# Two transformer layers: attention with convolution, routed experts, forget-gated attention, MLP

A Trainium2 kernel in Tile, and a series of changes to it. Each change is traced through the code, then its result is given.

The kernel runs two layers over 512 rows of width 1024, held as four 128-row blocks in xrow. Projection weights arrive through Stream objects: the sync queue loads a raw unit, ScalarE copies its rounded high half, a subtraction forms the low half, and mm3 multiplies with three matmuls per product. The first layer ends with 13 expert passes, each of which after the first combines the previous pass's Cr and yb into xrow, and a runtime branch, taken when `above > CAP`, handles experts with more rows than the passes hold for them. The second layer normalizes xrow, transposes it into xh and xl through PSUM banks, and feeds its projections from ws2. Tiles share 23 slots of tag "w", 6 of tag "h" and 8 PSUM banks; instructions are traced under `tc.manual_schedule()`, and semaphores follow from the tiles each instruction reads and writes.

## The inputs

The reference program's inputs, by name, type and shape:

~~~text
x: float32 [1, 512, 1024]
c: float32 [1, 1024]
ctx: float32 [1, 256, 1024]
c_ctx: float32 [1024]
w_mod: float32 [1, 1024, 6144]
b_mod: float32 [1, 6144]
norm_mix: float32 [1, 1024]
w_in: float32 [1, 1024, 4608]
rpb: float32 [1, 8, 15, 31]
w_att_out: float32 [1, 512, 1024]
conv_w: float32 [1, 31, 512]
conv_b: float32 [1, 512]
conv_ln_g: float32 [1, 512]
conv_ln_b: float32 [1, 512]
w_conv_out: float32 [1, 512, 1024]
w_o: float32 [1, 1024, 1024]
norm_ffn: float32 [1, 1024]
w_router_group: float32 [1, 1024, 4]
b_router_group: float32 [1, 4]
w_router_expert: float32 [1, 1024, 32]
b_router_expert: float32 [1, 32]
w_exp_gate: float32 [1, 32, 1024, 512]
w_exp_up: float32 [1, 32, 1024, 512]
w_exp_down: float32 [1, 32, 512, 1024]
final_norm: float32 [1024]
w_in_2: float32 [1, 1024, 2056]
b_f_2: float32 [1, 8]
pool_w_2: float32 [1, 4, 128, 128]
pool_scale_2: float32 [1, 512]
w_out_2: float32 [1, 1024, 1024]
ln1_g_2: float32 [1, 1024]
ln1_b_2: float32 [1, 1024]
w_mlp1_2: float32 [1, 1024, 4096]
w_mlp2_2: float32 [1, 4096, 1024]
ln2_g_2: float32 [1, 1024]
ln2_b_2: float32 [1, 1024]
~~~

## The kernel

This version passes the check below. Parts that the changes do not touch are left out, as marked.

~~~python
from contextlib import ExitStack
import numpy as np
import concourse.bass as bass
import concourse.tile as tile
from concourse import mybir
from concourse._compat import with_exitstack
F32 = mybir.dt.float32
F32R = mybir.dt.float32r
BF = mybir.dt.bfloat16
I32 = mybir.dt.int32
AF = mybir.ActivationFunctionType
ALU = mybir.AluOpType
AX = mybir.AxisListType
PSUM = bass.MemoryType.PSUM
P = 128
T = 512
D = 1024
KD = D // P
NT = T // P
CTX = 256
HD = 64
FE = 512
NE = 32
NFIX = 4
N_OF = [64] * 4 + [96] + [64] * 14 + [32] * 13
CAP = 64
PASSES = [(0, 1), (2, 3), (20, 21, 22, 23), (5, 6), (7, 8), (24, 25, 26, 27), (9, 10), (11, 12), (4, 19), (13, 14),
          (15, 16), (17, 18), (28, 29, 30, 31)]
N_POOL = 15
N_FT, N_DK, N_R1, N_R2 = 4, 2, 11, 2
IN_H = [f"{nm}{n}" for nm in ("k_", "q_", "u_") for n in range(4)] + [f"m1{f}" for f in range(2, 32)]
N_HALF, N_LAST = 2, 4
MOD_PE = range(4, 8)
N_EARLY, N_PRE = 7, 16
N_KQ, N_V, N_C, N_A, N_M, N_MR, N_G, N_AO = 4, 1, 9, 7, 13, 2, 4, 1
WROW = 8
GRID = 64
NEG = -1e30
ALPHA = float(2.0 ** 0.25)
TAPS = 31
HALO = 15
NW = 23
NH = 6
V_NORM, V_BSH, V_BSC = 0, 8, 16
V_CONVB, V_LNG, V_LNB, V_POOLS = 24, 28, 32, 36
V_C, V_CC, V_CONVW, V_BF = 40, 48, 56, 180
# ... lines 47 to 49 left out
def unit_table():
    one, two = [], []
    def cols(at, nm, w, n0, n=P):
        at.append((nm, (KD, n), [(w, 0, KD, n0, n)]))
    def add(at, nm, w, n0, ns):
        for n in ns:
            cols(at, f"{nm}{n}", w, n0 + P * n)
    cols(one, "g0", "w_in", 2048, 256)
    cols(one, "a0", "w_in", 1536, 256)
    for n in (2, 3):
        add(one, "g", "w_in", 2048, (n,))
        add(one, "a", "w_in", 1536, (n,))
    add(one, "k", "w_in", 512, (0, 1))
    add(one, "q", "w_in", 0, (0, 1))
    for n in range(4):
        one.append((f"v{n}", (2, 512), [("w_in", 2 * n, 2, 1024, 512)]))
    add(one, "k", "w_in", 512, (2, 3))
    add(one, "q", "w_in", 0, (2, 3))
    for n in range(8):
        add(one, "ga", "w_in", 2560, (n,))
        add(one, "gb", "w_in", 3584, (n,))
    for n in range(8):
        one.append((f"ao{n}", (KD, P), [("w_att_out", 0, 4, P * n, P), ("w_conv_out", 0, 4, P * n, P)]))
    for hf in range(2):
        for g in range(2):
            one.append((f"wo{hf}{g}", (4, 512), [("w_o", 4 * g, 4, 512 * hf, 512)]))
    add(two, "k_", "w_in_2", 1024, (0, 1))
    add(two, "q_", "w_in_2", 512, (0, 1))
    for n in range(4):
        two.append((f"v{n}", (2, 512), [("w_in_2", 2 * n, 2, 1536, 512)]))
    add(two, "k_", "w_in_2", 1024, (2,))
    add(two, "q_", "w_in_2", 512, (2,))
    add(two, "u_", "w_in_2", 0, (3,))
    add(two, "k_", "w_in_2", 1024, (3,))
    add(two, "q_", "w_in_2", 512, (3,))
    add(two, "u_", "w_in_2", 0, (2, 1, 0))
    for hf in range(2):
        for g in (1, 0):
            two.append((f"wo{hf}{g}", (4, 512), [("w_out_2", 4 * g, 4, 512 * hf, 512)]))
    add(two, "m1", "w_mlp1_2", 0, range(32))
    for i in range(16):
        two.append((f"m2{i}", (2, D), [("w_mlp2_2", 2 * i, 2, 0, D)]))
    return one, two
def _window(j):
    return (max(2 * j - 1, 0) * 64, min(2 * j + 3, 8) * 64)
class Stream:
    def __init__(self, units, src, load, split, load_ahead, split_ahead):
        self.load, self.split = load, split
        self.la, self.sa = load_ahead, split_ahead
# ... lines 99 to 105 left out
    def loads(self, upto):
        while self.nl < min(upto, len(self.items)):
            self.raw[self.nl] = self.load(*self.items[self.nl])
            self.nl += 1
    def splits(self, upto):
        while self.ns < min(upto, len(self.items)):
            name, shape, _ = self.items[self.ns]
            self.done[name], low = self.split(name, shape, self.raw.pop(self.ns))
            self.low.extend(low)
            self.ns += 1
    def finish(self):
        while self.low:
            self.low.pop(0)()
    def use(self, name):
        assert self.items[self.nu][0] == name
        self.ahead()
        self.finish()
        self.nu += 1
        return self.done.pop(name)
    def ahead(self):
        self.loads(self.nu + 1 + self.sa)
        self.splits(self.nu + 1 + self.sa)
        self.loads(self.nu + 1 + self.la)
@with_exitstack
def body(ctx, tc, a, out, dbg=None):
    nc = tc.nc
    cpool = ctx.enter_context(tc.tile_pool(name="const", bufs=1))
    wpool = ctx.enter_context(tc.tile_pool(name="w", bufs=NW))
    hpool = ctx.enter_context(tc.tile_pool(name="h", bufs=NH))
    spool = ctx.enter_context(tc.tile_pool(name="small", bufs=4))
    pp = ctx.enter_context(tc.tile_pool(name="ps", bufs=8, space=PSUM))
    dpool = ctx.enter_context(tc.tile_pool(name="dram", bufs=1, space=bass.MemoryType.DRAM))
    def slot(shape, name, dt=F32):
        return wpool.tile([P] + list(shape), dt, name=name, tag="w")
    def hslot(shape, name, dt=F32):
        return hpool.tile([P] + list(shape), dt, name=name, tag="h")
    def const(shape, name, dt=F32):
        return cpool.tile([P] + list(shape), dt, name=name)
    def bank(name, shape=(512,), parts=P):
        return pp.tile([parts] + list(shape), F32, name=name, tag="ps")
    def small(shape, name, dt=F32, bufs=None):
        return spool.tile([P] + list(shape), dt, name=name, tag=name, bufs=bufs)
    def tap(name, ap):
        if dbg is not None and name in dbg:
            nc.gpsimd.dma_start(dbg[name], ap)
    mm = nc.tensor.matmul
    tr = nc.tensor.transpose
    V, S, G = nc.vector, nc.scalar, nc.gpsimd
    ld = nc.sync.dma_start
    def copy(engine, dst, src):
        if engine is S:
            S.activation(dst, src, AF.Copy)
        else:
            V.tensor_copy(dst, src)
    def split(src, hi, lo, engine=None):
        copy(engine or S, hi, src)
        V.tensor_tensor(lo, src, hi, op=ALU.subtract)
    def mm3(o, lh, ll, rh, rl, start, stop):
        mm(o, lh, rh, start=start, stop=False, skip_group_check=True)
        mm(o, lh, rl, start=False, stop=False, skip_group_check=True)
        mm(o, ll, rh, start=False, stop=stop, skip_group_check=True)
    def rsqrt(r, v, shape):
        i = small(shape, f"rs_i{shape[0]}", I32, bufs=2)
        t = small(shape, f"rs_t{shape[0]}", bufs=2)
        V.tensor_scalar(i, v.bitcast(I32), 1, None, op0=ALU.logical_shift_right)
        V.tensor_scalar(r.bitcast(I32), i, -1.0, 1597463007.0, op0=ALU.mult, op1=ALU.add)
        for _ in rsqrt_steps(r, v, t):
            pass
    def rsqrt_steps(r, v, t):
        for _ in range(3):
            V.tensor_tensor(t, r, r, op=ALU.mult)
            yield
            V.scalar_tensor_tensor(t, t, -0.5, v, op0=ALU.mult, op1=ALU.mult)
            yield
            V.scalar_tensor_tensor(r, t, 1.5, r, op0=ALU.add, op1=ALU.mult)
            yield
    def rsqrt1(r, v, factor):
        i, t, y = small([1], "rs_i", I32, bufs=4), small([1], "rs_t", bufs=4), small([1], "rs_y", bufs=4)
        V.tensor_scalar(i, v.bitcast(I32), 1, None, op0=ALU.logical_shift_right)
        yield
        V.tensor_scalar(y.bitcast(I32), i, -1.0, 1597463007.0, op0=ALU.mult, op1=ALU.add)
        yield
        for c in (3.0, 12.0, 768.0):
            V.scalar_tensor_tensor(t, y, v, y, op0=ALU.mult, op1=ALU.mult)
            yield
            V.scalar_tensor_tensor(y, t, c, y, op0=ALU.subtract, op1=ALU.mult)
            yield
        V.tensor_scalar(r, y, factor / -8192.0, None, op0=ALU.mult)
    def in_turn(gens, rounds=1000):
        while gens and rounds:
            rounds -= 1
            for g in list(gens):
                if next(g, gens) is gens:
                    gens.remove(g)
    def row_scale(r, ss, eps, n):
        V.tensor_scalar(ss, ss, 1.0 / D, eps, op0=ALU.mult, op1=ALU.add)
        rsqrt(r, ss, [n])
    def load_unit(name, shape, src):
        raw = (hslot if np.prod(shape) <= 1024 else slot)(shape, name + "r")
        ld(raw, src)
        return raw
    def split_unit(name, shape, raw):
        if np.prod(shape) <= 1024 and name in IN_H:
            hi, lo, n = hslot(shape, name + "h", F32R), hslot(shape, name + "l", F32R), shape[0]
        elif np.prod(shape) <= 1024:
            both, n = slot([2] + list(shape), name + "p", F32R), shape[0]
            hi, lo = both[:, 0], both[:, 1]
        else:
            hi, lo, n = slot(shape, name + "h", F32R), slot(shape, name + "l", F32R), shape[0] // 2
        low = []
        for i in range(0, shape[0], n):
            z = slice(i, i + n)
            copy(S, hi[:, z], raw[:, z])
            low.append(lambda E=V, z=z: E.tensor_tensor(lo[:, z], raw[:, z], hi[:, z], op=ALU.subtract))
        return (hi, lo), low
    units1, units2 = unit_table()
    ws = Stream(units1, a["stream1"], load_unit, split_unit, 2, 1)
    ctx.enter_context(tc.manual_schedule())
    vec = const([NV], "vec")
    ld(vec, a["vec"])
    cst = const([NC_], "cst")
    ld(cst, a["cst"])
    ident = cst[:, C_ID:C_ID + P]
    def load_x(nm):
        xt = [slot([2, D], f"{nm}{i}") for i in range(2)]
        for i in range(2):
            ld(xt[i], a["x_rows"][i])
        return [xt[t // 2][:, t % 2, :] for t in range(NT)]
    xrow = load_x("x")
    def load_mod(ch, half):
        t = slot([4, 512], f"wmod{ch}_{half}")
        ld(t, a["w_mod"][ch, half])
        return t
    wm = {}
    for ch in (0, 2):
        wm[ch] = [load_mod(ch, half) for half in range(2)]
    ws.loads(4)
    for ch in (1, 3):
        wm[ch] = [load_mod(ch, half) for half in range(2)]
    ct_ = slot([2, D], "ctx")
    ld(ct_, a["ctx_rows"])
    sil = const([KD, 32], "sil")
    V.memset(sil, 0.0)
    th = small([16], "th", bufs=1)
    S.activation(th, vec[:, V_C:V_C + 16], AF.Tanh, scale=0.5)
    V.tensor_scalar(th, th, 1.0, 0.5, op0=ALU.add, op1=ALU.mult)
    V.tensor_tensor(sil[:, :, 0], th[:, 0:8], vec[:, V_C:V_C + 8], op=ALU.mult)
    V.tensor_tensor(sil[:, :, 1], th[:, 8:16], vec[:, V_CC:V_CC + 8], op=ALU.mult)
    cw = const([4, TAPS], "cw")
    V.tensor_scalar(cw.rearrange("p a b -> p (a b)"), vec[:, V_CONVW:V_CONVW + 4 * TAPS], 0.5, None, op0=ALU.mult)
    ones_r = const([P], "ones_r", F32R)
    V.tensor_copy(ones_r, cst[:, C_ONE:C_ONE + P])
    ss = const([8], "ss")
    rstd = const([8], "rstd")
# ... lines 260 to 262 left out
    def norm_rows(rws, c0):
        n = len(rws)
        for i, r in enumerate(rws):
            if i % 2:
                V.scalar_tensor_tensor(tmp[:, 1], r, 1.0, r, op0=ALU.mult, op1=ALU.mult,
                                       accum_out=ss[:, c0 + i:c0 + i + 1])
            else:
                S.activation(tmp[:, 0], r, AF.Square, accum_out=ss[:, c0 + i:c0 + i + 1])
        row_scale(rstd[:, c0:c0 + n], ss[:, c0:c0 + n], 1e-6, n)
        for i, r in enumerate(rws):
            V.tensor_scalar(r, r, rstd[:, c0 + i:c0 + i + 1], None, op0=ALU.mult)
    def tr_rows(rws, c0, dst):
        for i, xn in enumerate(rws):
            for g in range(2):
                ps = bank(f"xtr{c0 + i}_{g}", (4, P))
# ... lines 278 to 280 left out
    mcol, A1, pcol = {}, {}, {}
    def mod_cols(ch, between=lambda: None):
        half, n = ch % 2, ch // 2
        if half not in pcol:
# ... lines 285 to 292 left out
        for b in range(4):
            mm(pcol[half][:, n, b, :], m[:, b * P:(b + 1) * P], cst[:, C_SEL2:C_SEL2 + 2], start=True, stop=True,
               skip_group_check=True)
    def mod_done(half):
        mcol[half] = const([2, 4, 2], f"mcol{half}")
        for n in range(2):
# ... lines 299 to 313 left out
    hT_l = [slot([4, T], f"hTl{g}", F32R) for g in range(2)]
    def modulated(half):
        hs = [tmp2[:, k // 2, 512 * (k % 2):512 * (k % 2) + 512] for k in range(4)]
        for k in range(6):
# ... lines 318 to 325 left out
    def HT(k, sl=slice(None)):
        return hT_h[k // 4][:, k % 4, sl], hT_l[k // 4][:, k % 4, sl]
# ... lines 328 to 334 left out
    ws.finish()
    def proj_cols(w, c, ps, ks=range(KD), ctxs=False):
        for k in ks:
            lh, ll = w[0][:, k, c * P:(c + 1) * P], w[1][:, k, c * P:(c + 1) * P]
            rh, rl = (hc[0][:, k, :], hc[1][:, k, :]) if ctxs else HT(k)
            mm3(ps, lh, ll, rh, rl, k == 0, k == KD - 1)
    def seq(ap):
        return ap.rearrange("p (r h c) -> p h r c", r=8, h=8)
    def blk(ap):
        return ap.rearrange("p (h r c) -> p h r c", h=8, r=8)
# ... lines 345 to 360 left out
    def conv_run(n):
        while n and conv:
            if next(conv[0], 0) == 0:
                conv.pop(0)
            else:
                n -= 1
    def glu(i, pg, pa):
        s_ = tmp[:, i % 2, 512:1024]
        S.activation(s_, pg, AF.Tanh, scale=0.5)
        V.scalar_tensor_tensor(s_, s_, 1.0, pa, op0=ALU.add, op1=ALU.mult)
        S.activation(seq(u[:, i, :]), blk(s_), AF.Copy)
        conv.append(conv_steps(i))
# ... lines 373 to 375 left out
    def glu_01(ks):
        for n in range(2):
            for k in ks:
                for c in range(2):
                    proj_cols(wg_a[n], c, pss[2 * c + n], (k,))
# ... lines 381 to 399 left out
    def ends():
        for g in range(2):
            for z, src in enumerate((hT_h[g], hT_l[g])):
                for e in range(2):
                    copy(S, hE[:, z, 4 * g:4 * g + 4, 64 * e:64 * e + 64], src[:, :, 448 * e:448 * e + 64])
# ... lines 405 to 432 left out
    def q_proj(i):
        w = ws.use(f"q{i}")
        ps = bank(f"q{i}")
        proj_cols(w, 0, ps)
        S.activation(qT[:, i, :], ps, AF.Copy, scale=0.125)
        yield
    def chain(gens):
        for g in gens:
            yield from g
# ... lines 442 to 514 left out
    def AT(k):
        return ats[k // 2][:, 0, k % 2, :], ats[k // 2][:, 1, k % 2, :]
    biases = {}
    def load_bias(hp):
        biases[hp] = slot([2, NBIAS], f"bias{hp}")
        ld(biases[hp], a["bias"][hp])
# ... lines 521 to 568 left out
    def s_done(hp, ps):
        split(ps, *AT(hp))
# ... lines 571 to 573 left out
    def CV(k):
        return cv[0][:, k, :], cv[1][:, k, :]
# ... lines 576 to 611 left out
    mod_w = {}
    def mod_load(n, half):
        if n < len(mod_todo):
            nm, c = mod_todo[n]
            mod_w[n, half] = load_mod(mod_of[nm] + c, half)
    def mod_rows(n):
        nm, c = mod_todo[n]
        ch = mod_of[nm] + c
        if n == 0:
            mod_load(0, 0)
            mod_load(0, 1)
        cs = slice(512 * c, 512 * c + 512)
        t = slot([4, 512], f"mr{ch}")
        acc = t[:, 0]
        ld(t[:, 3], a["b_mod"][:, ch * 512:ch * 512 + 512].to_broadcast([P, 512]))
        if nm == "sc2" and c == 1:
            nf = slot([D], "nf")
            ld(nf, a["norm_ffn"].to_broadcast([P, D]))
        yield
        if n in MOD_PE:
            pm = bank(f"mp{ch}")
            for k in range(KD):
                mm(pm[32 * (k % 4):32 * (k % 4) + 32], sil[:, k, :], mod_w[n, k // 4][:, k % 4, :],
                   start=(k < 4), stop=(k >= 4), tile_position=(0, 32 * (k % 4)), skip_group_check=True)
                if k % 4 == 3:
                    del mod_w[n, k // 4]
                    mod_load(n + 1, k // 4)
            copy(S, acc, pm)
            yield
            ps = bank(f"mb{ch}")
            mm(ps, cst[:, C_SELB:C_SELB + P], acc, start=True, stop=True)
        else:
            for k in range(KD):
                src = mod_w[n, k // 4][:, k % 4, :]
                if k == 0:
                    V.tensor_scalar(acc, src, sil[:, k, 0:1], None, op0=ALU.mult)
                else:
                    V.scalar_tensor_tensor(acc, src, sil[:, k, 0:1], acc, op0=ALU.mult, op1=ALU.add)
                if k % 4 == 3:
                    del mod_w[n, k // 4]
                    mod_load(n + 1, k // 4)
                if k % 2:
                    yield
            t2 = hslot([2, 512], f"mt{ch}", F32R)
            split(acc, t2[:, 0], t2[:, 1], V)
            yield
            yield
            ps = bank(f"mb{ch}")
            mm(ps, ones_r, t2[:, 0], start=True, stop=False)
            mm(ps, ones_r, t2[:, 1], start=False, stop=True)
        V.tensor_tensor(bc[nm][:, cs], ps, t[:, 3], op=ALU.add)
        if c == 1:
            if nm in ("g1", "g2"):
                V.tensor_scalar(bc[nm], bc[nm], 0.5, None, op0=ALU.mult)
            if nm == "sc2":
                V.scalar_tensor_tensor(bc[nm], bc[nm], 1.0, nf, op0=ALU.add, op1=ALU.mult)
        yield
    modr = chain(mod_rows(n) for n in range(len(mod_todo)))
    def mod_run(n):
        for _ in range(n):
            if next(modr, 0) == 0:
                return
    sgs = [None] * 4
    def gate_proj(i):
        if i % 2 == 0:
            sgs[i // 2] = slot([4, T], f"sg{i // 2}")
        for z, nm in enumerate(("ga", "gb")):
            w = ws.use(f"{nm}{i}")
            ps = bank(f"{nm}{i}")
            proj_cols(w, 0, ps)
            S.activation(sgs[i // 2][:, 2 * z + i % 2, :], ps, AF.Tanh, scale=0.5)
            yield
    fill = chain([k_proj(2), k_proj(3), q_proj(2), q_proj(3)] + [gate_proj(i) for i in range(6)])
    def s_work(n):
# ... lines 686 to 688 left out
        elif n == N_C:
            conv_run(200)
            tap("conv", cacc)
        elif n < N_C + 5:
            conv_ln(n - N_C - 1)
# ... lines 694 to 696 left out
    for _ in fill:
        mod_run(4)
    tap("kT", kT); tap("qT", qT)
    if dbg is not None and "att" in dbg:
        o = slot((4, T), "dbga")
        for z in range(4):
# ... lines 703 to 708 left out
    def ZT(k, sl=slice(None)):
        return tuple(zts[k // 2][:, n + k % 2, sl] for n in (0, 2))
    for i in range(8):
        if i == 6:
            xrow = load_x("xr")
        sg, c = sgs[i // 2], i % 2
        if c == 0:
# ... lines 716 to 741 left out
    LE, LG = const([NT, 32], "LE"), const([NT, 4], "LG")
# ... lines 743 to 756 left out
    def b_logits():
        for k in range(KD):
            mm(pbl, bT[:, k * P:(k + 1) * P], wr[:, k, :], start=(k == 0), stop=(k == KD - 1))
        V.tensor_tensor(blr, pbl, br, op=ALU.add)
# ... lines 761 to 776 left out
    def out_tr(t, hf):
        ps = bank(f"xT{t}{hf}")
        for b in range(4):
            tr(ps[:, b * P:(b + 1) * P], xrow[t][:, (4 * hf + b) * P:(4 * hf + b + 1) * P], ident)
        copy(S, ops[t, hf][1][:, 1], ps)
    def out_lg(t, hf):
        r = ops.pop((t, hf))[1]
        for k in range(4):
            mm(lgs[:, t], r[:, 1, k * P:(k + 1) * P], wrA[:, 4 * hf + k, :], start=(t + hf + k == 0),
               stop=(hf + k == 4), skip_group_check=True)
    def out_scale(t):
        r = rs2[:, t:t + 1]
        V.tensor_scalar(ss2[:, 0, t:t + 1], ss2[:, 0, t:t + 1], ss2[:, 1, t:t + 1], D * 1e-6, op0=ALU.add, op1=ALU.add)
        yield
        yield from rsqrt1(r, ss2[:, 0, t:t + 1], 32.0)
    def out_logits(t):
        r = rs2[:, t:t + 1]
        V.scalar_tensor_tensor(LE[:, t], lgs[:, t, 0:32], r, blr[:, 0:32], op0=ALU.mult, op1=ALU.add)
        V.scalar_tensor_tensor(LG[:, t], lgs[:, t, 32:36], r, blr[:, 32:36], op0=ALU.mult, op1=ALU.add)
# ... lines 796 to 805 left out
    X = const([11, 32], "X")
# ... lines 807 to 809 left out
    def over(ap, n):
        return ap.unsqueeze(1).to_broadcast([P, NT, n])
    class Route:
        def __init__(self, t0, t1):
            self.t0, self.t1, self.n = t0, t1, t1 - t0
            self.buf, self.at = hslot([1024], f"rtmp{t0}"), 0
        def tile(self, w):
            c = self.at
            self.at += self.n * w
            return self.buf[:, c:c + self.n * w]
        def b(self, ap, m):
            return ap.unsqueeze(2).to_broadcast([P, ap.shape[1], m])
        def rows(self, ap):
            return ap.unsqueeze(1)
        def first(self, oh, val, top, m):
# ... lines 825 to 831 left out
            idx = self.tile(j // self.n)
# ... lines 833 to 836 left out
        def choose(self):
# ... lines 838 to 840 left out
            self.gm, self.m1, self.m2 = self.tile(1), self.tile(4), self.tile(4)
            self.goh, self.o1, self.o2, em = self.tile(4), self.tile(32), self.tile(32), self.tile(32)
# ... lines 843 to 866 left out
        def rank(self):
            ts = slice(self.t0, self.t1)
            V.scalar_tensor_tensor(rank[:, ts, :], prk[:, ts, :], 1.0, asb[:, ts, :], op0=ALU.add, op1=ALU.mult)
        def gates(self):
# ... lines 871 to 873 left out
            eg, gs, d, den = self.tile(4), self.tile(1), self.tile(4), self.tile(4)
# ... lines 875 to 902 left out
    def load_experts(n):
        for _ in range(min(n, len(wq))):
            p, nm, hf = wq.pop(0)
            if p not in e_at:
                e_at[p] = p if p < NFIX else nc.sync.value_load(permi[0:1, p:p + 1], min_val=0, max_val=NE - 1)
            t = slot([2, D] if nm == "d" else [4, FE], f"w{nm}{p}{hf}")
            expert_half(t, nm, hf, e_at[p])
            we[p, nm, hf] = t
# ... lines 911 to 965 left out
    def col_of(i):
        ps_ = PASSES[i]
        return slice(ps_[0], ps_[-1] + 1, ps_[1] - ps_[0])
    def places(quad, ts=range(NT)):
        for t in ts:
            for h in range(min(2, len(PASSES) - 2 * quad)):
                for c0, w, c in parts(2 * quad + h):
                    m = c.stop - c.start
                    V.tensor_tensor(Dq[:, t, P * h + c0:P * h + c0 + m * w].rearrange("p (m w) -> p m w", m=m),
                                    cst[:, C_IOTA + 1:C_IOTA + 1 + w].unsqueeze(1).to_broadcast([P, m, w]),
                                    rank[:, t, c].unsqueeze(2).to_broadcast([P, m, w]), op=ALU.is_equal)
    def dispatch(quad, ts=range(NT), pss=None, ks=range(KD)):
        for k in ks:
            if k % 2 == 0 and ts[0] == 0:
# ... lines 980 to 989 left out
    def h2_cols(dst, ps, k):
        if k % 2:
            V.tensor_scalar(dst[:, k, :], ps, ABc[:, 0, k:k + 1], ABc[:, 1, k:k + 1], op0=ALU.mult, op1=ALU.add)
        else:
            S.activation(dst[:, k, :], ps, AF.Identity, scale=ABc[:, 0, k:k + 1], bias=ABc[:, 1, k:k + 1])
    def swiglu(pG, pU, act, t_):
        S.activation(t_, pG, AF.Tanh, scale=0.5)
        V.scalar_tensor_tensor(t_, t_, 1.0, pG, op0=ALU.add, op1=ALU.mult)
        V.tensor_tensor(act, t_, pU, op=ALU.mult)
    def transposed(act, aT, nm):
        pa = bank(f"pa{nm}")
        for k in range(4):
            tr(pa[:, k * P:(k + 1) * P], act[:, k * P:(k + 1) * P], ident)
        copy(S, aT, pa)
    def scale_y(ps, gsl, y, cs, yf):
        V.scalar_tensor_tensor(yf, ps, gsl, bc["g2"][:, cs], op0=ALU.mult, op1=ALU.mult)
        split(yf, y[0][:, cs], y[1][:, cs])
    def combine(C, y, nm, t, hf):
        cs = slice(512 * hf, 512 * hf + 512)
        ps = bank(f"pf{nm}{t}{hf}")
        mm(ps, C[:, t * P:(t + 1) * P], y[0][:, cs], start=True, stop=False)
        mm(ps, C[:, t * P:(t + 1) * P], y[1][:, cs], start=False, stop=True)
        V.tensor_tensor(xrow[t][:, cs], xrow[t][:, cs], ps, op=ALU.add)
# ... lines 1013 to 1015 left out
    for hf in range(2):
        for t in range(NT):
# ... lines 1018 to 1033 left out
            if t < 3:
# ... lines 1035 to 1039 left out
                if t == 2:
                    rts[0].ranks()
                    rts[0].rank()
                    in_turn(steps, N_R1)
                    places(0, (0,))
                    yr = y_rows(2, 1)
                    next(yr)
                else:
                    in_turn(steps)
            else:
                load_experts(N_PRE - N_EARLY)
                out_tr(3, 1)
                in_turn(steps + [yr])
                rts[1].ranks()
                dispatch(0, (0,), px, range(4, KD))
# ... lines 1055 to 1059 left out
                places(0, (1,))
                in_turn([sc])
            tap(f"xmid{t}", xrow[t])
    out_lg(3, 1)
    dispatch(0, (1,), px)
# ... lines 1065 to 1067 left out
    next(yr)
    in_turn([rb.choose()])
    rb.ranks()
    rb.rank()
# ... lines 1072 to 1074 left out
    next(order)
    dispatch(0, (2,), px)
    dispatch(0, (3,), px)
    for r_ in (rts[0], rts[1], rb):
        r_.gates()
    tap("gate", gate); tap("rank", rank)
    def products(ps, lhs, rhs, i, start, stop):
        w = min(N_OF[p] for p in PASSES[i])
        c = 0
        for p in PASSES[i]:
            for c in range(c, c + N_OF[p], w):
                mm(ps[c:c + w], lhs[:, c:c + w], rhs(p), start=start, stop=stop, skip_group_check=True)
            c += w
    last = len(PASSES) - 1
    for i, ps_ in enumerate(PASSES):
        if i == 2:
            above = nc.values_load(most[0:1, 0:1], min_val=0, max_val=T)
        quad, pr_ = divmod(i, 2)
        nw = len(ps_)
        pG, pU = bank(f"pG{i}"), bank(f"pU{i}")
        for nm, ps in (("g", pG), ("u", pU)):
            for hf in range(2):
                for kk in range(4):
                    k = 4 * hf + kk
                    products(ps, xT[:, k, 128 * pr_:128 * pr_ + 128], lambda p: we[p, nm, hf][:, kk, :], i,
                             k == 0, k == KD - 1)
                if i == 0 and (nm, hf) in (("g", 1), ("u", 0)):
                    next(order)
                load_experts(nw)
        act, t_, aT = mt
        swiglu(pG, pU, act, t_)
        pgs, pC = bank(f"pgs{i}", (4,)), bank(f"pC{i}")
        for t in range(NT):
            d_ = Dq[:, t, P * pr_:P * pr_ + P].bitcast(F32)
            mm(pgs[:, 0:nw], d_, gate[:, t, col_of(i)], start=(t == 0), stop=(t == NT - 1))
            tr(pC[:, t * P:(t + 1) * P], d_, ident)
        nxt = pr_ == 1 and i < last
        if nxt:
            places(quad + 1)
        if i:
            for th_ in halves:
                combine(Cr, yb, i, *th_)
        gsl = small([1], "gsl", bufs=2)
        c = 0
        for s, p in enumerate(ps_):
            V.tensor_copy(gsl[c:c + N_OF[p]], pgs[c:c + N_OF[p], s:s + 1])
            c += N_OF[p]
        copy(S, Cr, pC)
        transposed(act, aT, i)
        if nxt:
            dispatch(quad + 1, pss={})
        pys = [bank(f"py{i}{hf}") for hf in range(2)]
        for hf, k in [(hf, k) for hf in range(2) for k in range(4)] if i < last else [
                (hf, k) for k2 in (0, 2) for hf in range(2) for k in (k2, k2 + 1)]:
            cs = slice(512 * hf, 512 * hf + 512)
            products(pys[hf], aT[:, k * P:(k + 1) * P], lambda p: we[p, "d", k // 2][:, k % 2, cs], i, k == 0, k == 3)
            if k == 3:
                scale_y(pys[hf], gsl, yb, cs, mt[hf])
        for p in ps_:
            for nm in "gud":
                for hf in range(2):
                    del we[p, nm, hf]
        load_experts(2 * nw)
    with tc.If(above > CAP):
        om = slot([2048], "om")
        fl_ = om[:, 0:512].rearrange("p (a b) -> p a b", a=4)
        fb, fi, fe, fw = (fl_[:, n, :] for n in range(4))
        for b in range(4):
            V.tensor_scalar(fb.rearrange("p (e b) -> p e b", b=4)[:, :, b], cnt, float(CAP + P * b), None, op0=ALU.is_gt)
        V.memset(fe, 1.0)
        V.tensor_tensor_scan(fi, fe, fb, 0.0, op0=ALU.mult, op1=ALU.add)
        nit = om[:, 512:514]
        nit_i = const([1], "nit_i", I32)
        V.tensor_copy(nit_i, fi[:, P - 1:P])
        V.tensor_tensor(fi, fi, fb, op=ALU.mult)
        lists = om[:, 544:576].rearrange("p (a b) -> p a b", a=2)
        for i_ in range(16):
            V.tensor_scalar(fw, fi, float(i_ + 1), None, op0=ALU.is_equal)
            V.tensor_tensor(fe, fw, cst[:, C_EOF:C_EOF + P], op=ALU.mult)
# ... lines 1154 to 1156 left out
        V.scalar_tensor_tensor(lists[:, 1, :], lists[:, 0, :], -4.0, lists[:, 1, :], op0=ALU.mult, op1=ALU.add)
        V.tensor_scalar(lists[:, 1, :], lists[:, 1, :], float(P), float(CAP + 1), op0=ALU.mult, op1=ALU.add)
        V.memset(nit[:, 0:1], 0.0)
        with tc.For_i(0, nc.values_load(nit_i[0:1, 0:1], min_val=0, max_val=16), 1):
            sel = om[:, 576:608].rearrange("p (a b) -> p a b", a=2)
            ev = om[:, 608:610]
            ei = const([1], "oei", I32)
            for n in range(2):
                V.tensor_scalar(sel[:, n, :], cst[:, C_IOTA:C_IOTA + 16], nit[:, 0:1], None, op0=ALU.is_equal)
# ... lines 1166 to 1171 left out
            pick = om[:, 768:1120].rearrange("p (a b) -> p a b", a=11)
            V.tensor_tensor(pick, X[:, :, 0:32], eh.unsqueeze(1).to_broadcast([P, 11, 32]), op=ALU.mult)
            V.reduce_sum(rg, pick, axis=AX.X)
            V.tensor_copy(ei, rg[:, 9:10])
            e_reg = nc.sync.value_load(ei[0:1, 0:1], min_val=0, max_val=NE - 1)
            ow = {}
            for nm in "gud":
                for hf in range(2):
                    ow[nm, hf] = slot([2, D] if nm == "d" else [4, FE], f"o{nm}{hf}")
                    expert_half(ow[nm, hf], nm, hf, e_reg)
            V.tensor_tensor(ev[:, 1:2], ev[:, 1:2], rg[:, 10:11], op=ALU.add)
            V.tensor_scalar(rg[:, 0:4], rg[:, 0:4], ev[:, 1:2], None, op0=ALU.subtract)
            Do = slot([NT, P], "oD", F32R)
            for t in range(NT):
                V.tensor_scalar(Do[:, t, :], cst[:, C_IOTA:C_IOTA + P], rg[:, t:t + 1], None, op0=ALU.is_equal)
            xTo = slot([KD, P], "oxT")
            for k in range(KD):
                ps = bank(f"ox{k}", (P,))
                for t in range(NT):
                    for n, h_ in enumerate((yh, yl)):
                        mm(ps, h_[t // 2][:, t % 2, k * P:(k + 1) * P], Do[:, t, :], start=(t == 0 and n == 0),
                           stop=(t == NT - 1 and n == 1))
                h2_cols(xTo, ps, k)
            pG, pU = bank("opG"), bank("opU")
            for nm, ps in (("g", pG), ("u", pU)):
                for k in range(KD):
                    mm(ps, xTo[:, k, :], ow[nm, k // 4][:, k % 4, :], start=(k == 0), stop=(k == KD - 1))
            omt = slot([4, 512], "omt")
            swiglu(pG, pU, omt[:, 0], omt[:, 1])
            transposed(omt[:, 0], omt[:, 2], "o")
            pgs, pC = bank("opgs", (1,)), bank("opC")
            for t in range(NT):
                d_ = Do[:, t, :].bitcast(F32)
                mm(pgs, d_, rg[:, 4 + t:5 + t], start=(t == 0), stop=(t == NT - 1))
                tr(pC[:, t * P:(t + 1) * P], d_, ident)
            gsl = om[:, 684:685]
            V.tensor_copy(gsl, pgs)
            oC = slot([512], "oC", F32R)
            copy(S, oC, pC)
            oy = [slot([D], f"oy{n}", F32R) for n in range(2)]
            for hf in range(2):
                cs = slice(512 * hf, 512 * hf + 512)
                ps = bank(f"opy{hf}")
                for k in range(4):
                    mm(ps, omt[:, 2, k * P:(k + 1) * P], ow["d", k // 2][:, k % 2, cs], start=(k == 0), stop=(k == 3))
                scale_y(ps, gsl, oy, cs, omt[:, hf])
            for th_ in halves:
                combine(oC, oy, "o", *th_)
    ws2 = Stream(units2, a["stream2"], load_unit, split_unit, 2, 1)
    ws2.loads(2)
    fn = slot([D], "fn")
    ld(fn, a["final_norm"].to_broadcast([P, D]))
    ws2.splits(1)
    ws2.low.pop(0)(G)
    assert not ws2.low
    ss3, rs3 = const([2, NT], "ss3"), const([NT], "rs3")
    xn3 = [slot([2, D], f"xn3{i}") for i in range(2)]
    junk = slot([512], "junk")
    def final_scale(ts):
        v, r = ss3[:, 0, ts], rs3[:, ts]
        i, t = small([2], "rs_i2", I32, bufs=2), small([2], "rs_t2", bufs=2)
        V.tensor_tensor(v, v, ss3[:, 1, ts], op=ALU.add)
        yield
        V.tensor_scalar(v, v, 1.0 / D, 1e-6, op0=ALU.mult, op1=ALU.add)
        yield
        V.tensor_scalar(i, v.bitcast(I32), 1, None, op0=ALU.logical_shift_right)
        yield
        V.tensor_scalar(r.bitcast(I32), i, -1.0, 1597463007.0, op0=ALU.mult, op1=ALU.add)
        yield
        yield from rsqrt_steps(r, v, t)
    xh = [slot([4, T], f"x2h{g}", F32R) for g in range(2)]
    xl = [slot([4, T], f"x2l{g}", F32R) for g in range(2)]
    xf = slot([2, T], "xf")
    pxs = {}
    def final_tr(k, ts):
        if ts[0] == 0:
            pxs[k] = bank(f"x2tr{k}")
        for t in ts:
            tr(pxs[k][:, t * P:(t + 1) * P], xn3[t // 2][:, t % 2, k * P:(k + 1) * P], ident)
        if ts[-1] == NT - 1:
            f_ = xf[:, k % 2]
            S.activation(seq(f_), blk(pxs[k]), AF.Copy, scale=vec[:, V_FN + k:V_FN + k + 1])
            split(f_, xh[k // 4][:, k % 4, :], xl[k // 4][:, k % 4, :], V)
    def final_half(t, hf):
        combine(Cr, yb, "last", t, hf)
        S.activation(junk, xrow[t][:, 512 * hf:512 * hf + 512], AF.Square, accum_out=ss3[:, hf, t:t + 1])
    def final_rows(t):
        xn = xn3[t // 2][:, t % 2]
        if t % 2:
            S.activation(xn, xrow[t], AF.Copy, scale=rs3[:, t:t + 1])
        else:
            V.tensor_scalar(xn, xrow[t], rs3[:, t:t + 1], None, op0=ALU.mult)
        tap(f"x3{t}", xrow[t])
    def final_halves(todo):
        for th_ in todo:
            final_half(*th_)
            yield
            yield
            yield
    for _ in final_halves([(t, 0) for t in range(NT)] + [(0, 1), (1, 1), (2, 1)]):
        pass
    in_turn([final_halves([(3, 1)]), final_scale(slice(0, 2))])
    for n in range(2):
        if n:
            in_turn([final_scale(slice(2, 4))])
        for t in (2 * n, 2 * n + 1):
            final_rows(t)
        if n == 0:
            for k in range(N_FT):
                final_tr(k, (0, 1))
    for k in range(N_FT):
        final_tr(k, (2, 3))
    for t in range(NT):
        V.tensor_tensor(xrow[t], xn3[t // 2][:, t % 2], fn, op=ALU.mult)
    def XT(k, sl=slice(None)):
        return xh[k // 4][:, k % 4, sl], xl[k // 4][:, k % 4, sl]
    def proj2(w, c, ps, ks=range(KD)):
        for k in ks:
            cs = slice(c * P, (c + 1) * P)
            mm3(ps, w[0][:, k, cs], w[1][:, k, cs], *XT(k), k == 0, k == KD - 1)
    qk2 = {nm: slot([4, T], f"{nm}2T") for nm in "kq"}
    def kq_proj(nm, i):
        w = ws2.use(f"{nm}_{i}")
        ps = bank(f"p2{nm}{i}")
        proj2(w, 0, ps, range(4))
        yield
        proj2(w, 0, ps, range(4, KD))
        S.activation(qk2[nm][:, i, :], ps, AF.Copy, scale=1.0 if nm == "k" else -0.125)
        yield
    def u_proj(i):
        w = ws2.use(f"u_{i}")
        ps = bank(f"p2u{i}")
        proj2(w, 0, ps, range(4))
        yield
        proj2(w, 0, ps, range(4, KD))
        copy(S, pt_[:, 2 + i % 2, :], ps)
        u_done.append(i)
        yield
    pf = bank("pf", (T,), 8)
    w, ps = ws2.use("k_0"), bank("p2k0")
    for k in range(KD):
        if k + N_FT < KD:
            final_tr(k + N_FT, range(NT))
        proj2(w, 0, ps, (k,))
        mm3(pf, wfs[:, 0, k], wfs[:, 1, k], *XT(k), k == 0, k == KD - 1)
    S.activation(qk2["k"][:, 0, :], ps, AF.Copy)
    flt = slot([4, T], "fl")
    f0, f1, f2, f3 = (flt[0:8, n, :] for n in range(4))
    cfd = dpool.tile([8, T], F32, name="cfd")
    cfb = [slot([4, T], f"cfb{i}") for i in range(2)]
    def forget():
        V.tensor_scalar(f0, pf, vec[0:8, V_BF:V_BF + 1], None, op0=ALU.add)
        V.scalar_tensor_tensor(f1, f0, -1.0, f0, op0=ALU.mult, op1=ALU.max)
        S.activation(f1, f1, AF.Exp, scale=-1.0)
        yield
        V.tensor_scalar(f0, f0, 0.0, None, op0=ALU.min)
        V.tensor_scalar(f2, f1, 1.0, None, op0=ALU.add)
        S.activation(f3, f2, AF.Ln)
        yield
        V.tensor_tensor(f0, f0, f3, op=ALU.subtract)
        V.scalar_tensor_tensor(f1, f2, -1.0, f1, op0=ALU.add, op1=ALU.subtract)
        S.activation(f3, f3, AF.Exp, scale=-1.0)
        V.tensor_tensor(f1, f1, f3, op=ALU.mult)
        V.tensor_tensor(f0, f0, f1, op=ALU.add)
        V.memset(f1, 1.0)
        V.tensor_tensor_scan(f2, f1, f0, 0.0, op0=ALU.mult, op1=ALU.add)
        tap("cf", f2)
        yield
    fg = forget()
# ... lines 1341 to 1350 left out
    for g in range(4):
        w = ws2.use(f"v{g}")
        if g == 1:
            ld(cfd, f2)
        if g == 2:
            for i in range(2):
                ld(cfb[i], cfd[4 * i:4 * i + 4].unsqueeze(0).to_broadcast([P, 4, T]))
        for t in range(NT):
            for kk in range(2):
# ... lines 1360 to 1364 left out
    def CC(k, sl=slice(None)):
        return ccs[k // 4][:, k % 4, sl], ccs[2 + k // 4][:, k % 4, sl]
# ... lines 1367 to 1387 left out
    def f_chunks(n, s):
        hp, j = divmod(n, 4)
        h = 2 * hp + s
        return [(P * i, slice(0, P), v2[:, i, h * HD:(h + 1) * HD]) for i in range(j + 1)]
    def f_done(hp, ps):
        hi, lo = CC(4 + hp)
        S.activation(blk(hi), seq(ps), AF.Copy)
        V.tensor_tensor(blk(lo), seq(ps), blk(hi), op=ALU.subtract)
# ... lines 1396 to 1433 left out
    def o2_early():
        for ks in ((4, 5, 6), (3, 2)):
            for t in range(2):
                o2_mm(t, 0, ks)
            yield
# ... lines 1439 to 1442 left out
    def f_work(n):
        next(fill2, 0)
        next(pools, 0)
        if n > N_POOL:
            next(pools, 0)
# ... lines 1448 to 1466 left out
    def residual(t, hf, ps, mv, st):
        cs = slice(512 * hf, 512 * hf + 512)
        V.scalar_tensor_tensor(xrow[t][:, cs], xrow[t][:, cs], ALPHA, ps, op0=ALU.mult, op1=ALU.add)
        moments(xrow[t], mv, st, hf)
# ... lines 1471 to 1497 left out
    rl = slot([4, T], "rl")
    def mlp1(w, ps, ts):
        for k in range(KD):
            mm3(ps[:, ts], w[0][:, k, :], w[1][:, k, :], bh[k // 4][:, k % 4, ts], bl[k // 4][:, k % 4, ts],
                k == 0, k == KD - 1)
    def square_relu(f, ps):
        r = rl[:, f % 4]
        S.activation(r, ps, AF.Relu)
        V.tensor_tensor(hid[f // 4][:, f % 4, :], r, r, op=ALU.mult)
# ... lines 1507 to 1528 left out
    def split_hid(i):
        if i < 16:
            hs[i] = slot([2, 2, T], f"hs{i}", F32R)
            h = hid[i // 2][:, 2 * (i % 2):2 * (i % 2) + 2, :]
            split(h, hs[i][:, 0], hs[i][:, 1])
    acc = [[bank(f"acc{t}{hf}") for hf in range(2)] for t in range(NT)]
    def mlp2(i, t, hf):
        ts, cs = slice(t * P, (t + 1) * P), slice(512 * hf, 512 * hf + 512)
        for z in range(2):
            mm3(acc[t][hf], hs[i][:, 0, z, ts], hs[i][:, 1, z, ts], w2s[i][0][:, z, cs], w2s[i][1][:, z, cs],
                i + z == 0, i == 15 and z == 1)
# ... lines 1540 to 1578 left out
def _pc(v):
    return np.asarray(v, np.float32).reshape(-1, P).T
def order_rows(x):
    return np.ascontiguousarray(x.reshape(8, 8, 8, -1).transpose(1, 0, 2, 3).reshape(T, -1))
# ... lines 1583 to 1585 left out
    def pieces(w, n):
        return np.ascontiguousarray(w.reshape(n, P, -1).transpose(1, 0, 2))
# ... lines 1588 to 1641 left out
def kernel(**inputs):
# ... lines 1643 to 1647 left out
    for name, x in packed.items():
        arrays[f"in_{name}_dram"] = x
        aps[name] = nc.dram_tensor(f"in_{name}_dram", x.shape, mybir.dt.from_np(x.dtype),
                                   kind="ExternalInput").ap()
    out = nc.dram_tensor("out_0_dram", (T, D), F32, kind="ExternalOutput").ap()
# ... lines 1653 to 1658 left out
~~~

## The check

Each version is built for the chip and then run in the instruction-level simulator with its race detector on. The run must end, and the outputs must be finite and agree with the reference within bounds. A version can fail by a data race (a PSUM bank conflict among them), a semaphore race, a deadlock, NaN or inf, wrong values, a read of memory that it has not written, or a refusal by the build. The simulator fills memory that was never written with NaN and refuses most reads of bytes that still belong to an earlier tile. Tile gives a tile its slot at its first write; tiles of one tag take their slots in the order in which the code first writes them, while other ready work may be reordered; a deadlock over slots is found when the kernel is built.

## Change 1, to the kernel above

~~~diff
--- before.py
+++ after.py
@@ -165,32 +165,20 @@
         mm(o, lh, rl, start=False, stop=False, skip_group_check=True)
         mm(o, ll, rh, start=False, stop=stop, skip_group_check=True)
     def rsqrt(r, v, shape):
-        i = small(shape, f"rs_i{shape[0]}", I32, bufs=2)
-        t = small(shape, f"rs_t{shape[0]}", bufs=2)
-        V.tensor_scalar(i, v.bitcast(I32), 1, None, op0=ALU.logical_shift_right)
-        V.tensor_scalar(r.bitcast(I32), i, -1.0, 1597463007.0, op0=ALU.mult, op1=ALU.add)
-        for _ in rsqrt_steps(r, v, t):
+        for _ in rsqrt1(r, v, 1.0, shape):
             pass
-    def rsqrt_steps(r, v, t):
-        for _ in range(3):
-            V.tensor_tensor(t, r, r, op=ALU.mult)
-            yield
-            V.scalar_tensor_tensor(t, t, -0.5, v, op0=ALU.mult, op1=ALU.mult)
-            yield
-            V.scalar_tensor_tensor(r, t, 1.5, r, op0=ALU.add, op1=ALU.mult)
-            yield
-    def rsqrt1(r, v, factor):
-        i, t, y = small([1], "rs_i", I32, bufs=4), small([1], "rs_t", bufs=4), small([1], "rs_y", bufs=4)
-        V.tensor_scalar(i, v.bitcast(I32), 1, None, op0=ALU.logical_shift_right)
-        yield
-        V.tensor_scalar(y.bitcast(I32), i, -1.0, 1597463007.0, op0=ALU.mult, op1=ALU.add)
-        yield
-        for c in (3.0, 12.0, 768.0):
-            V.scalar_tensor_tensor(t, y, v, y, op0=ALU.mult, op1=ALU.mult)
-            yield
-            V.scalar_tensor_tensor(y, t, c, y, op0=ALU.subtract, op1=ALU.mult)
-            yield
-        V.tensor_scalar(r, y, factor / -8192.0, None, op0=ALU.mult)
+    def rsqrt1(r, v, factor, shape=(1,)):
+        n = f"{shape[0]}" if shape[0] > 1 else ""
+        t, y = small(shape, "rs_t" + n, bufs=4), small(shape, "rs_y" + n, bufs=4)
+        V.tensor_scalar(y, v, -0.5, None, op0=ALU.pow)
+        yield
+        V.tensor_tensor(t, y, y, op=ALU.mult)
+        yield
+        V.tensor_tensor(t, t, v, op=ALU.mult)
+        yield
+        V.scalar_tensor_tensor(y, t, 3.0, y, op0=ALU.subtract, op1=ALU.mult)
+        yield
+        V.tensor_scalar(r, y, factor / -2.0, None, op0=ALU.mult)
     def in_turn(gens, rounds=1000):
         while gens and rounds:
             rounds -= 1
@@ -216,7 +204,7 @@
         for i in range(0, shape[0], n):
             z = slice(i, i + n)
             copy(S, hi[:, z], raw[:, z])
-            low.append(lambda E=V, z=z: E.tensor_tensor(lo[:, z], raw[:, z], hi[:, z], op=ALU.subtract))
+            low.append(lambda z=z: V.tensor_tensor(lo[:, z], raw[:, z], hi[:, z], op=ALU.subtract))
         return (hi, lo), low
     units1, units2 = unit_table()
     ws = Stream(units1, a["stream1"], load_unit, split_unit, 2, 1)
@@ -1222,26 +1210,16 @@
     fn = slot([D], "fn")
     ld(fn, a["final_norm"].to_broadcast([P, D]))
     ws2.splits(1)
-    ws2.low.pop(0)(G)
-    assert not ws2.low
     ss3, rs3 = const([2, NT], "ss3"), const([NT], "rs3")
     xn3 = [slot([2, D], f"xn3{i}") for i in range(2)]
     junk = slot([512], "junk")
-    def final_scale(ts):
-        v, r = ss3[:, 0, ts], rs3[:, ts]
-        i, t = small([2], "rs_i2", I32, bufs=2), small([2], "rs_t2", bufs=2)
-        V.tensor_tensor(v, v, ss3[:, 1, ts], op=ALU.add)
-        yield
-        V.tensor_scalar(v, v, 1.0 / D, 1e-6, op0=ALU.mult, op1=ALU.add)
-        yield
-        V.tensor_scalar(i, v.bitcast(I32), 1, None, op0=ALU.logical_shift_right)
-        yield
-        V.tensor_scalar(r.bitcast(I32), i, -1.0, 1597463007.0, op0=ALU.mult, op1=ALU.add)
-        yield
-        yield from rsqrt_steps(r, v, t)
+    def final_scale(t):
+        V.tensor_scalar(ss3[:, 0, t:t + 1], ss3[:, 0, t:t + 1], ss3[:, 1, t:t + 1], D * 1e-6, op0=ALU.add, op1=ALU.add)
+        yield
+        yield from rsqrt1(rs3[:, t:t + 1], ss3[:, 0, t:t + 1], 32.0)
     xh = [slot([4, T], f"x2h{g}", F32R) for g in range(2)]
     xl = [slot([4, T], f"x2l{g}", F32R) for g in range(2)]
-    xf = slot([2, T], "xf")
+    xf = hslot([2, T], "xf")
     pxs = {}
     def final_tr(k, ts):
         if ts[0] == 0:
@@ -1262,25 +1240,18 @@
         else:
             V.tensor_scalar(xn, xrow[t], rs3[:, t:t + 1], None, op0=ALU.mult)
         tap(f"x3{t}", xrow[t])
-    def final_halves(todo):
-        for th_ in todo:
-            final_half(*th_)
-            yield
-            yield
-            yield
-    for _ in final_halves([(t, 0) for t in range(NT)] + [(0, 1), (1, 1), (2, 1)]):
-        pass
-    in_turn([final_halves([(3, 1)]), final_scale(slice(0, 2))])
-    for n in range(2):
-        if n:
-            in_turn([final_scale(slice(2, 4))])
-        for t in (2 * n, 2 * n + 1):
-            final_rows(t)
-        if n == 0:
-            for k in range(N_FT):
-                final_tr(k, (0, 1))
-    for k in range(N_FT):
-        final_tr(k, (2, 3))
+    for t in range(NT):
+        final_half(t, 0)
+    final_half(0, 1)
+    for t in range(NT):
+        if t + 1 < NT:
+            final_half(t + 1, 1)
+        in_turn([final_scale(t)])
+        final_rows(t)
+        if t == 1:
+            ws2.finish()
+        for k in range(N_FT):
+            final_tr(k, (t,))
     for t in range(NT):
         V.tensor_tensor(xrow[t], xn3[t // 2][:, t % 2], fn, op=ALU.mult)
     def XT(k, sl=slice(None)):
~~~

The change computes reciprocal square roots with ALU.pow and one Newton step, finishes the last rows one t at a time, moves xf to tag "h", and defers the first ws2 low half to ws2.finish(). Two things are to be checked: whether the NH slots hold xf beside every tile ws2.use("k_0") first writes, and whether rsqrt1 gives every caller factor/sqrt(v) with the right sign and accuracy.

`NH = 6`. `ws2.loads(2)` writes k_0r and k_1r, `ws2.splits(1)` writes k_0h, and `ws2.finish()` at t 1 writes k_0l and frees k_0r. At t 3 `final_tr(k, (t,))` first writes xf. Inside `ws2.use("k_0")`, `ahead()` writes k_1h and loads q_0r. Now k_1r, k_0h, k_0l, xf, k_1h and q_0r hold all six, and `finish()` needs a seventh for k_1l.

That subtraction itself reads k_1r and k_1h; q_0r is read by a later `use`. xf is read until the splits of `final_tr(k + N_FT, range(NT))`, and `proj2(w, 0, ps, (k,))` needs their results before it is done with k_0h and k_0l. Those splits are vector instructions traced behind the waiting subtraction, so no slot returns: the circle is closed.

In rsqrt1, t becomes y\*y\*v, t minus 3.0 is negative, and `factor / -2.0` restores the sign, giving factor\*y\*(3 - y\*y\*v)/2. A relative error e in the power shrinks to about 1.5e². The factors 1.0 and 32.0, the root of D, fit their callers. The slots break.

Verdict: it deadlocks.

Result: the version deadlocked.

~~~text
DeadlockException: Deadlock detected!
Tile k_1l_6909 (needed by I-6913, InstTensorTensor from kernel.py::207) is waiting for a slot of tag 'h' of pool 'h' (bufs=6); all of that tag's slots are held by k_0h_6779, k_0l_6780, k_1h_6908, k_1r_6775, q_0r_6911, xf_6791.
If the tiles on a line above must be live at the same time, raise bufs= for their tag or give some of them another tag.
  line 1624, in kernel: with tile.TileContext(nc) as tc:
~~~

## Change 2, to the kernel above

~~~diff
--- before.py
+++ after.py
@@ -216,7 +216,7 @@
         for i in range(0, shape[0], n):
             z = slice(i, i + n)
             copy(S, hi[:, z], raw[:, z])
-            low.append(lambda E=V, z=z: E.tensor_tensor(lo[:, z], raw[:, z], hi[:, z], op=ALU.subtract))
+            low.append(lambda z=z: V.tensor_tensor(lo[:, z], raw[:, z], hi[:, z], op=ALU.subtract))
         return (hi, lo), low
     units1, units2 = unit_table()
     ws = Stream(units1, a["stream1"], load_unit, split_unit, 2, 1)
@@ -1222,23 +1222,13 @@
     fn = slot([D], "fn")
     ld(fn, a["final_norm"].to_broadcast([P, D]))
     ws2.splits(1)
-    ws2.low.pop(0)(G)
-    assert not ws2.low
     ss3, rs3 = const([2, NT], "ss3"), const([NT], "rs3")
     xn3 = [slot([2, D], f"xn3{i}") for i in range(2)]
     junk = slot([512], "junk")
-    def final_scale(ts):
-        v, r = ss3[:, 0, ts], rs3[:, ts]
-        i, t = small([2], "rs_i2", I32, bufs=2), small([2], "rs_t2", bufs=2)
-        V.tensor_tensor(v, v, ss3[:, 1, ts], op=ALU.add)
-        yield
-        V.tensor_scalar(v, v, 1.0 / D, 1e-6, op0=ALU.mult, op1=ALU.add)
-        yield
-        V.tensor_scalar(i, v.bitcast(I32), 1, None, op0=ALU.logical_shift_right)
-        yield
-        V.tensor_scalar(r.bitcast(I32), i, -1.0, 1597463007.0, op0=ALU.mult, op1=ALU.add)
-        yield
-        yield from rsqrt_steps(r, v, t)
+    def final_scale(t):
+        V.tensor_scalar(ss3[:, 0, t:t + 1], ss3[:, 0, t:t + 1], ss3[:, 1, t:t + 1], D * 1e-6, op0=ALU.add, op1=ALU.add)
+        yield
+        yield from rsqrt1(rs3[:, t:t + 1], ss3[:, 0, t:t + 1], 32.0)
     xh = [slot([4, T], f"x2h{g}", F32R) for g in range(2)]
     xl = [slot([4, T], f"x2l{g}", F32R) for g in range(2)]
     xf = slot([2, T], "xf")
@@ -1262,25 +1252,18 @@
         else:
             V.tensor_scalar(xn, xrow[t], rs3[:, t:t + 1], None, op0=ALU.mult)
         tap(f"x3{t}", xrow[t])
-    def final_halves(todo):
-        for th_ in todo:
-            final_half(*th_)
-            yield
-            yield
-            yield
-    for _ in final_halves([(t, 0) for t in range(NT)] + [(0, 1), (1, 1), (2, 1)]):
-        pass
-    in_turn([final_halves([(3, 1)]), final_scale(slice(0, 2))])
-    for n in range(2):
-        if n:
-            in_turn([final_scale(slice(2, 4))])
-        for t in (2 * n, 2 * n + 1):
-            final_rows(t)
-        if n == 0:
-            for k in range(N_FT):
-                final_tr(k, (0, 1))
-    for k in range(N_FT):
-        final_tr(k, (2, 3))
+    for t in range(NT):
+        final_half(t, 0)
+    final_half(0, 1)
+    for t in range(NT):
+        if t + 1 < NT:
+            final_half(t + 1, 1)
+        in_turn([final_scale(t)])
+        final_rows(t)
+        if t == 1:
+            ws2.finish()
+        for k in range(N_FT):
+            final_tr(k, (t,))
     for t in range(NT):
         V.tensor_tensor(xrow[t], xn3[t // 2][:, t % 2], fn, op=ALU.mult)
     def XT(k, sl=slice(None)):
~~~

The change replaces the paired final scaling with a per-t loop of final_half, final_scale, final_rows and final_tr, and defers the first ws2 low half to ws2.finish() on the vector engine. Two things are to be checked: whether the four pxs banks held from t 0 to 3 leave combine the banks it needs, and whether both ss3 columns of row t are written before final_scale(t).

Tag "ps" has `bufs=8`. At t 0 `final_tr(k, (t,))` takes `bank(f"x2tr{k}")` for k 0 to 3, and ScalarE reads these four at t 3. Between them only `final_half(2, 1)` and `final_half(3, 1)` call `combine`, each with one bank that its own vector add releases. Six banks at most are in use. Each transpose fills its own 128 columns; the Trainium skill's PSUM page says that clearing written-bits leaves data in place, and nothing accumulates in these banks.

`final_half(t, 0)` runs for all four rows first, then `final_half(0, 1)`. Iteration t traces `final_half(t + 1, 1)` ahead of `final_scale(t)`, so column ss3[:, 1, t] was written one iteration earlier, or before the loop for t 0. The in-place sum touches only row t's column, which no later activation writes.

`ws2.finish()` at t 1 writes k_0l and frees k_0r. With xf in tag "w", `ws2.use("k_0")` then holds k_1r, k_0h, k_0l, k_1h, q_0r and k_1l: six of `NH = 6`.

Verdict: it passes the check.

Result: the version passed the check.

## Change 3, on top of change 2

~~~diff
--- before.py
+++ after.py
@@ -1231,7 +1231,7 @@
         yield from rsqrt1(rs3[:, t:t + 1], ss3[:, 0, t:t + 1], 32.0)
     xh = [slot([4, T], f"x2h{g}", F32R) for g in range(2)]
     xl = [slot([4, T], f"x2l{g}", F32R) for g in range(2)]
-    xf = slot([2, T], "xf")
+    xf = hslot([2, T], "xf")
     pxs = {}
     def final_tr(k, ts):
         if ts[0] == 0:
~~~

The change allocates xf from hpool under tag "h" instead of from wpool under tag "w". Two things are to be checked: whether every "h" tile that ws2.use("k_0") first writes can get a slot without waiting on the later final_tr(k + N_FT) calls that use xf, and whether xf takes its slot in an order consistent with k_0's low half, written by ws2.finish().

Tag "h" has `NH = 6` slots. When `ws2.use("k_0")` begins, k_1r, k_0h, k_0l and xf hold four of them. Its `ahead()` runs `self.splits(self.nu + 1 + self.sa)`, which writes k_1h, and `self.loads(self.nu + 1 + self.la)`, which loads q_0r. All six are held, and `finish()` must now write k_1l on the vector engine.

k_1r and k_1h are inputs of that very subtraction, and q_0r waits for a later split. xf still has readers: the four calls `final_tr(k + N_FT, range(NT))` come after `use`, and their vector splits are traced behind the subtraction. k_0h and k_0l serve `proj2(w, 0, ps, (k,))` up to k 7, which reads xh and xl blocks that those same splits fill. The subtraction waits for a slot, and each slot waits for the subtraction or for work behind it.

`ws2.finish()` is called at t 1, and xf is first written at t 3, so k_0l precedes xf in the tag's order and k_0r is free by then. That place holds; k_1l has no slot.

Verdict: it deadlocks.

Result: the version deadlocked.

~~~text
DeadlockException: Deadlock detected!
Tile k_1l_6991 (needed by I-6995, InstTensorTensor from kernel.py::219) is waiting for a slot of tag 'h' of pool 'h' (bufs=6); all of that tag's slots are held by k_0h_6841, k_0l_6842, k_1h_6990, k_1r_6837, q_0r_6993, xf_6853.
If the tiles on a line above must be live at the same time, raise bufs= for their tag or give some of them another tag.
  line 1636, in kernel: with tile.TileContext(nc) as tc:
~~~

## Change 4, to the kernel above

~~~diff
--- before.py
+++ after.py
@@ -216,7 +216,7 @@
         for i in range(0, shape[0], n):
             z = slice(i, i + n)
             copy(S, hi[:, z], raw[:, z])
-            low.append(lambda E=V, z=z: E.tensor_tensor(lo[:, z], raw[:, z], hi[:, z], op=ALU.subtract))
+            low.append(lambda z=z: V.tensor_tensor(lo[:, z], raw[:, z], hi[:, z], op=ALU.subtract))
         return (hi, lo), low
     units1, units2 = unit_table()
     ws = Stream(units1, a["stream1"], load_unit, split_unit, 2, 1)
@@ -1135,7 +1135,7 @@
                 for hf in range(2):
                     del we[p, nm, hf]
         load_experts(2 * nw)
-    with tc.If(above > CAP):
+    with tc.If(nc.values_load(most[0:1, 0:1], min_val=0, max_val=T) > CAP):
         om = slot([2048], "om")
         fl_ = om[:, 0:512].rearrange("p (a b) -> p a b", a=4)
         fb, fi, fe, fw = (fl_[:, n, :] for n in range(4))
@@ -1222,8 +1222,6 @@
     fn = slot([D], "fn")
     ld(fn, a["final_norm"].to_broadcast([P, D]))
     ws2.splits(1)
-    ws2.low.pop(0)(G)
-    assert not ws2.low
     ss3, rs3 = const([2, NT], "ss3"), const([NT], "rs3")
     xn3 = [slot([2, D], f"xn3{i}") for i in range(2)]
     junk = slot([512], "junk")
@@ -1281,6 +1279,7 @@
                 final_tr(k, (0, 1))
     for k in range(N_FT):
         final_tr(k, (2, 3))
+    ws2.finish()
     for t in range(NT):
         V.tensor_tensor(xrow[t], xn3[t // 2][:, t % 2], fn, op=ALU.mult)
     def XT(k, sl=slice(None)):
~~~

The change takes the branch's condition from a load of most at the tc.If instead of from the one in pass 2, and moves the first ws2 low-half subtraction from the GpSimd engine to a vector instruction traced by ws2.finish() after final_tr. Two things are to be checked: whether k_0's low half has an "h" slot and is written before proj2 reads it, and whether most still holds its value when nc.values_load reads it.

`ws2.loads(2)` writes k_0r and k_1r, and `ws2.splits(1)` writes k_0h and queues one subtraction, since n equals `shape[0]`. The new `ws2.finish()` calls it without an argument, which the lambda still accepts; k_0l becomes the fourth of `NH = 6` tiles and k_0r is released. `ws2.use("k_0")` adds k_1h, q_0r and k_1l, so k_1r, k_0h, k_0l, k_1h, q_0r and k_1l make exactly six, with xf in tag "w". `proj2` takes `w[1]` from this same pair after both calls, so its matmuls wait for the subtraction's write.

The kernel above loads `most[0:1, 0:1]` at `if i == 2`, so its value is traced before pass 2. The same expression now stands in the `tc.If` header. A tile's slot returns only after all its accessors, and this load is one of them, so the bytes stay with most through pass 12. Passes 2 to 12 write banks, gsl, mt, Cr, yb, Dq, xT, xrow and expert weights. The bounds 0 and T and the comparison with CAP are unchanged.

Verdict: it passes the check.

Result: the version passed the check.

## Change 5, to the kernel above

~~~diff
--- before.py
+++ after.py
@@ -1222,8 +1222,6 @@
     fn = slot([D], "fn")
     ld(fn, a["final_norm"].to_broadcast([P, D]))
     ws2.splits(1)
-    ws2.low.pop(0)(G)
-    assert not ws2.low
     ss3, rs3 = const([2, NT], "ss3"), const([NT], "rs3")
     xn3 = [slot([2, D], f"xn3{i}") for i in range(2)]
     junk = slot([512], "junk")
~~~

The change removes the early GpSimd subtraction for the first ws2 unit and its assertion, leaving that entry in ws2.low for ws2.use("k_0") to emit on the vector engine. Two things are to be checked: whether the NH slots suffice for k_0's and k_1's low halves when finish() follows the ahead() load of q_0, and whether k_0's low half is written before proj2 reads it.

`ws2.loads(2)` and `ws2.splits(1)` leave k_0r, k_1r and k_0h in three of `NH = 6` slots, with k_0's subtraction queued in `ws2.low`. `ws2.use("k_0")` first runs `ahead()`: `splits` writes k_1h and queues a second subtraction, and `loads` brings q_0r, so five slots are held. `finish()` then pops from the front. k_0l takes the sixth slot; its inputs k_0r and k_0h are already written, so nothing later is needed for it to run. It is k_0r's last reader, and k_0r's slot goes to k_1l, the next tile of the tag. xf is a `slot` tile of tag "w" and takes none of the six.

`use` calls `self.finish()` before `return self.done.pop(name)`, so the pair bound to w has its low half traced before `proj2(w, 0, ps, (k,))`. The first matmul reading `w[1]` waits on that vector write through the tile. The lambda keeps `E=V` as its default, and `self.low.pop(0)()` passes no argument, so the vector engine performs both subtractions with the operands k_0 and k_1 captured.

Verdict: it passes the check.

Result: the version passed the check.
